# A change to a kernel

A Trainium2 kernel in raw Bass. Each change is traced through the code before it is run; then its result is given, and at the end why.

## The inputs

From the reference program:

~~~python
D_MODEL = 1024
BATCH = 1
SEQ = 256
DEPTH = 1
EPS = 1e-5
HYENA_WIDTH = D_MODEL // 2
SHORT_CONV = 3
FILTER_EMB_DIM = 17
FILTER_BANDS = (FILTER_EMB_DIM - 1) // 2
FILTER_HIDDEN = 64
DECAY_TARGET = 1e-2
FAST_DECAY_PCT = 0.3
SLOW_DECAY_PCT = 1.5
ATTN_HEADS = 4
ATTN_HEAD_DIM = 64
ATTN_V_DIM = 2 * ATTN_HEAD_DIM
ATTN_WIDTH = ATTN_HEADS * ATTN_V_DIM
Q_BLOCK = 128
N_BRANCHES = 2
IN_COLS = 3 * HYENA_WIDTH + 3 * ATTN_WIDTH + N_BRANCHES * D_MODEL
N_EXPERTS = 32
TOP_K = 4
D_EXPERT = D_MODEL
SWIGLU_LIMIT = 7.0
SWIGLU_ALPHA = 1.702
EXPERT_BLOCK = 256
kernel_name = "hybrid_hyena_diffattn_moe_adaln"
~~~

The reference program's inputs, by name, type and shape:

~~~text
x: float32 [1, 256, 1024]
c: float32 [1, 1024]
w_ada: float32 [1, 1024, 6144]
b_ada: float32 [1, 6144]
norm_mix_g: float32 [1, 1024]
w_in: float32 [1, 1024, 5120]
b_in: float32 [1, 5120]
hy_conv_w: float32 [1, 3, 1536]
hy_conv_b: float32 [1, 1536]
filt_w1: float32 [1, 17, 64]
filt_b1: float32 [1, 64]
filt_w2: float32 [1, 64, 64]
filt_b2: float32 [1, 64]
filt_w3: float32 [1, 64, 64]
filt_b3: float32 [1, 64]
filt_w4: float32 [1, 64, 1024]
filt_freq: float32 [1, 64]
hy_d_skip: float32 [1, 512]
lambda_qk: float32 [1, 4, 64]
attn_subln_g: float32 [1, 128]
w_hy_out: float32 [1, 512, 1024]
w_attn_out: float32 [1, 512, 1024]
w_mix_out: float32 [1, 1024, 1024]
norm_ffn_g: float32 [1, 1024]
w_router: float32 [1, 1024, 32]
b_router: float32 [1, 32]
w_gate_up: float32 [1, 32, 1024, 2048]
b_gate_up: float32 [1, 32, 2048]
w_down: float32 [1, 32, 1024, 1024]
b_down: float32 [1, 32, 1024]
final_norm_g: float32 [1024]
~~~

## The kernel

This version passes the check below. Parts that the changes do not touch are left out, as marked.

~~~python
import math
from contextlib import ExitStack
import concourse.bass as bass
from concourse import mybir
F32 = mybir.dt.float32
I32 = mybir.dt.int32
U32 = mybir.dt.uint32
ALU = mybir.AluOpType
ACT = mybir.ActivationFunctionType
AX = mybir.AxisListType
P = 128
D = 1024
L = 256
TT = L // P
KD = D // P
HW = 512
CT = HW // P
HEADS = 4
E = 32
TOPK = 4
FE = 1024
SLOTS = 64
ITEMS = 48
EXTRA = ITEMS - E
EPS = 1e-5
LAM_INIT = 0.2
SLOPES = [2.0 ** (-8.0 * (h + 1) / HEADS) for h in range(HEADS)]
TWO_PI = 2.0 * math.pi
TAB = {}
# ... lines 30 to 34 left out
TABW = _at
# ... lines 36 to 70 left out
def build(nc, a, out):
    with ExitStack() as ctx:
        regions = {}
        top = [0]
        def region(name, words):
            regions[name] = (top[0], words)
            top[0] += words
        for name, words in (
                ("ring", 24576), ("dft", 1024), ("inv", 1024), ("qm", 2048), ("ur", 12 * 258), ("uc", 3072),
                ("kf", 2560), ("x", 2048), ("adr", 1536), ("on", 512), ("xn", 2048), ("ht", 2048),
                ("kt", 1024), ("ve", 1024), ("sc", 1024), ("at", 512), ("ab", 512),
                ("g1b", 1024), ("g2b", 1024), ("gub", 1024),
                ("tab", TABW), ("prm", 128), ("prmT", 128), ("lam", 256), ("bv", 512), ("br", 32),
                ("cs", 256), ("mask", 128), ("modc", 48), ("tiny", 1040)):
            region(name, words)
        arena = ctx.enter_context(nc.sbuf_tensor("arena", [P, top[0]], F32))
        table_i = ctx.enter_context(nc.sbuf_tensor("table_i", [1, 64], I32))
        ps = ctx.enter_context(nc.psum_tensor("ps", [P, 8, 512], F32))
        def at(name, off=0, words=None):
            o, w = regions[name]
            words = w - off if words is None else words
            assert off + words <= w, name
            return arena[:, o + off:o + off + words]
        def tab(name):
            o, w = TAB[name]
            return at("tab", o, w)
        def span(name, off, words):
            o = regions[name][0] + off
            return arena[:, o:o + words]
# ... lines 100 to 102 left out
        NJ, NC = 4, 2
# ... lines 104 to 110 left out
        Y = at("ur", 0, 2048).rearrange("p (f c) -> p f c", f=4)
# ... lines 112 to 138 left out
        cs = at("cs").rearrange("p (k r) -> p k r", k=KD)
        wr = at("lam").rearrange("p (k e) -> p k e", k=KD)
        wr_scaled = at("cs").rearrange("p (k e) -> p k e", k=KD)
        modc = at("modc").rearrange("p (g q j) -> p g q j", g=3, q=4)
# ... lines 143 to 147 left out
        tiny_at = [0]
        def tiny(words):
            o = tiny_at[0]
            tiny_at[0] += words
            return at("tiny", o, words)
        ss, rs, ss4 = tiny(2), tiny(2), tiny(4)
# ... lines 154 to 166 left out
        M = tiny(64).rearrange("p (t e) -> p t e", t=TT)
        G = tiny(64).rearrange("p (t e) -> p t e", t=TT)
# ... lines 169 to 181 left out
        GT = oh_words
        hTp = at("ht", 0, 1024).rearrange("p (k s) -> p k s", k=KD)
        Sel = at("ht", 1024, 256).rearrange("p (t s) -> p t s", t=TT)
        Wt = at("ht", 1280, 256).rearrange("p (t s) -> p t s", t=TT)
        Wtmp = at("ht", 1536, 256).rearrange("p (t s) -> p t s", t=TT)
        Pw = at("ht", 1792, 256).rearrange("p (t q) -> p t q", t=TT)
        actT = tab("dist").rearrange("p (j s) -> p j s", j=4)
        u_sb, s_sb, g_sb = at("kf", 2024, 512), at("g1b", 0, 512), at("g1b", 512, 512)
        t_sb = act_o = u_sb
        mask = at("mask").rearrange("p (i s) -> p i s", i=2)
        fin = at("xn").rearrange("p (t d) -> p t d", t=TT)
        zT = at("sc", 0, 256)
        w1, w2, w3 = at("sc", 256, 64), at("sc", 320, 64), at("sc", 384, 64)
        hid = at("qm", 0, 256)
        ang, turns = at("kt", 0, 256), at("kt", 256, 256)
        C_C, C_BHY, C_BQ, C_BK, C_BG, C_W, C_CB, C_DS, C_SG, C_F = 0, 8, 20, 24, 28, 44, 80, 92, 96, 97
        def col(c, p0=0, p1=P):
            return prmT[p0:p1, c:c + 1]
        def sem(name):
            return ctx.enter_context(nc.semaphore(name))
        names = """tab_in x_in prm_in filt_in decay_in dft_in inv_in ada_in lam_in bv_in br_in wr_in gain_in
# ... lines 203 to 207 left out
            u_ps u_sb v_sb vT_rdy vt_ps vt_sb V_ps Y_rdy yT_ps yhy_rdy lam_a lam_e
            s_ps s_sb negm_rdy exp_done a_rdy aT_ps aT_sb o_ps o_sq on_rdy oT_ps oT_sb
            rb_ps rb_sb pj_ps pj_sb gat_rdy mix_ps x1_rdy x2_rdy x1_sq  x1T_ps bc_sb x1T_dve x1T_act exc_sb
            log_ps top_rdy top_exp m_rdy rank_ps cnt_ps cnt_sb ex_ps g_all gt_ps gt_sb tables sel0_rdy m01_rdy ga0_act ga0_dve
            consumed tr_done sc_done ga_done pt_done
            g_rdy sig_rdy act_rdy actT_rdy y_rdy ga_sb pt_sb sel_rdy wt_rdy mask_rdy
            sc_tile fin_sq fin_rdy dve_step act_step dve_loop pool_step""".split()
        S = {n: sem(n) for n in names}
        s_front = [sem(f"front_in{j}") for j in range(6)]
        s_slot = [sem(f"slot_in{k}") for k in range(11)]
        s_last = [sem(f"last_down_in{c}") for c in range(4)]
        pj_bank = (0, 1, 4, 5)
        class Steps:
            def __init__(self, eng, s, base=0):
                self.eng, self.s, self.base, self.n = eng, s, base, 0
            def __call__(self, ins):
                ins.then_inc(self.s, 1)
                self.n += 1
                self.eng.wait_ge(self.s, self.base + self.n)
            def start(self, ins):
                ins.then_inc(self.s, 1)
                self.n += 1
        def sig(eng, ins, name, value):
            ins.then_inc(S[name], 1)
            eng.wait_ge(S[name], value)
# ... lines 233 to 253 left out
        def block_view(b):
            kind = b[0]
            k = {"ada": 2, "in": 8, "hy": 4, "att": 4, "mix": 4}[kind]
            return ring[where[b] % 6].rearrange("p (k n) -> p k n", k=k)
        w_gu, w_dn = a["w_gate_up"], a["w_down"]
        in8, in9, hy, att, mix0, mix1 = (ring[where[b] % 6] for b in blocks[-6:])
        slots = [in8, span("dft", 0, 4096), in9, hy, att, span("ur", 4096, 4096), span("kt", 0, 4096), mix0, mix1,
                 span("ur", 0, 4096), span("x", 0, 4096)]
        NS = len(slots)
        A0, DA, B0, DB, PAIR = 0, NJ, NJ + NC, 2 * NJ + NC, 2 * (NJ + NC)
        FIXED = E // 2 - 1
        fixed_slot = [(PAIR * FIXED + i) % NS for i in range(DB)]
        uses_before = [sum(n % NS == k for n in range(PAIR * FIXED)) for k in range(NS)]
        def place(p, i):
            if isinstance(p, int):
                n = PAIR * p + i
                return slots[n % NS], s_slot[n % NS], 16 * (n // NS + 1)
            k = fixed_slot[i]
            return slots[k], s_slot[k], p * 16 + 16 * (uses_before[k] + 1 - FIXED)
        def piece(c):
            return slots[fixed_slot[DA + c // 2]][:, 2048 * (c % 2):2048 * (c % 2 + 1)]
        def used(p, i):
            return p * PAIR + i
        fgB = slots[fixed_slot[A0]][:, 0:D]
        junk = slots[fixed_slot[A0 + 1]][:, 0:2048]
        block = ctx.enter_context(nc.Block())
        @block.sync
        def _(sp):
            def wait_used(b):
                kind, i, j = b
                if kind == "ada":
# ... lines 285 to 302 left out
            for n, b in enumerate(blocks):
# ... lines 304 to 308 left out
                elif n == 2:
                    sp.dma_start(dft, a["t_dft"].rearrange("(t p) f -> p t f", p=P)).then_inc(S["dft_in"], 16)
            def gate_up(place_, expert, j):
                dst, landed, _ = place_
                src = w_gu[expert, j] if isinstance(expert, int) else w_gu[bass.ds(expert, 1), j]\
                    .rearrange("o p n -> p (o n)")
                sp.dma_start(dst, src).then_inc(landed, 16)
            def down(place_, expert, c):
                dst, landed, _ = place_
                src = w_dn[expert, c] if isinstance(expert, int) else w_dn[bass.ds(expert, 1), c]\
                    .rearrange("o p n -> p (o n)")
                sp.dma_start(dst, src).then_inc(landed, 16)
            wait_used(blocks[-6])
            gate_up(place(0, 0), 0, 0)
# ... lines 323 to 340 left out
            down(place(0, DB), 1, 0)
            def free(p, i):
                sp.wait_ge(S["consumed"], used(p, i - NS + 1))
            def pair_of(p, e_a, e_b):
                for j in range(NJ):
                    free(p, A0 + j)
                    gate_up(place(p, A0 + j), e_a, j)
                for c in range(NC):
                    if isinstance(p, int):
                        free(p, DA + c)
                    else:
                        sp.wait_ge(S["consumed"], used(p, c - 1))
                    down(place(p, DA + c), e_a, c)
                for j in range(NJ):
                    free(p, B0 + j)
                    gate_up(place(p, B0 + j), e_b, j)
                if isinstance(p, int):
                    for c in range(NC):
                        free(p, DB + c)
                        down(place(p, DB + c), e_b, c)
                else:
                    for c in range(4):
                        sp.wait_ge(S["consumed"], used(p, DA + c // 2 + 1))
                        sp.dma_start(piece(c), w_dn[bass.ds(e_b, 1), c // 2, :, 2048 * (c % 2):2048 * (c % 2 + 1)]
                                     .rearrange("o p n -> p (o n)")).then_inc(s_last[c], 16)
            def expert_of(index):
                return sp.value_load(table_i[0:1, bass.ds(index, 1)], min_val=0, max_val=E - 1)
            free(0, DB + 1)
            down(place(0, DB + 1), 1, 1)
            for p in range(1, FIXED):
                pair_of(p, 2 * p, 2 * p + 1)
            sp.wait_ge(S["tables"], 2)
            n_pairs = sp.value_load(table_i[0:1, 48:49], min_val=E // 2, max_val=ITEMS // 2)
            with sp.Fori(FIXED, n_pairs) as p:
                pair_of(p, expert_of(p * 2), expert_of(p * 2 + 1))
            q = sp.value_load(table_i[0:1, 49:50], min_val=E // 2 - 1, max_val=ITEMS // 2 - 1)
            sp.wait_ge(S["consumed"], used(q, DA))
            sp.dma_start(fgB, a["final_norm_g"][:].partition_broadcast(P)).then_inc(S["fg_in"], 16)
            for t in range(TT):
                for h in range(2):
                    sp.wait_ge(S["fin_rdy"], 2 * t + h + 1)
                    sp.dma_start(out[0, t * P:(t + 1) * P, 512 * h:512 * (h + 1)], fin[:, t, 512 * h:512 * (h + 1)])\
                        .then_inc(S["out_done"], 16)
            sp.wait_ge(S["out_done"], 16 * TT * 2)
        @block.gpsimd
        def _(pool):
            nc.gpsimd.memset(prm, 0.0).then_inc(S["prm_zero"], 1)
            pool.wait_ge(S["filt_sb"], TT)
            pool.wait_ge(S["kB_ps"], 2)
            nc.gpsimd.memset(uraw[:, :, 0:1], 0.0).then_inc(S["pad_zero"], 1)
            nc.gpsimd.memset(uraw[:, :, 257:258], 0.0).then_inc(S["pad_zero"], 1)
        @block.tensor
        def _(pe):
            mm = pe.matmul
            def bank(b, n=512, o=0):
                return ps[:, b, o:o + n]
            def front_in(b):
                n = where[b]
                pe.wait_ge(s_front[n % 6], 16 * (n // 6 + 1))
                return block_view(b)
# ... lines 401 to 403 left out
            pe.wait_ge(S["filt_in"], 16 * 5)
            mm(ps[0:64, 0, 0:256], w1[0:17, :], zT[0:17, :], start=True, stop=True).then_inc(S["f1_ps"], 1)
            pe.wait_ge(S["hid_1"], 1)
            mm(ps[0:64, 1, 0:256], w2[0:64, :], hid[0:64, :], start=True, stop=True).then_inc(S["f2_ps"], 1)
            pe.wait_ge(S["hid_2"], 1)
            mm(ps[0:64, 2, 0:256], w3[0:64, :], hid[0:64, :], start=True, stop=True).then_inc(S["f3_ps"], 1)
            def ada_first(b, js):
                for j in js:
# ... lines 412 to 425 left out
            def ada_cols(g, b):
                for j in range(4):
                    last = pe.transpose(bank(b, 128, j * 128), adr[g][:, j * P:(j + 1) * P], ident)
                return last
# ... lines 430 to 439 left out
            for s in range(2):
                for t in range(TT):
                    mm(bank(4 + 2 * s + t), hid[0:64, t * P:(t + 1) * P], w4[0:64, s * HW:(s + 1) * HW],
                       start=True, stop=True).then_inc(S["f4_ps"], 1)
            ada_first(3, (1,))
            pe.wait_ge(S["xn_rdy"], 1)
# ... lines 446 to 614 left out
            def mixed(t, c0, n, k):
                return mm(bank(7 if c0 == 768 else 2 * t + c0 // 512, n), merged[:, k, t * P:(t + 1) * P],
                          mix[k // 4][:, k % 4, c0:c0 + n], start=(k == 0), stop=(k == KD - 1), skip_group_check=True)
# ... lines 618 to 665 left out
            def add_x1(t, h):
                mm(bank(2 * t + h), ident, x1[:, t, h * 512:(h + 1) * 512], start=True, stop=False, skip_group_check=True)
# ... lines 668 to 677 left out
            pe.wait_ge(S["gub_in"], 32)
            pe.wait_ge(S["mask_rdy"], 1)
            biases(0)
            add_x1(1, 0)
# ... lines 682 to 698 left out
            def expert_sums():
                pe.wait_ge(S["cnt_sb"], 2)
                mm(bank(1, 48, 384), cntT2[0:E, :], tri[0:E, 0:48], start=True, stop=True).then_inc(S["ex_ps"], 1)
            def gather(p):
                pe.wait_ge(S["sel_rdy"], p + 1)
                for half in range(2):
                    b = 7 - half
                    if half and isinstance(p, int) and p == 1:
                        pe.wait_ge(S["gt_sb"], 1)
                    for kk in range(4):
                        k = 4 * half + kk
                        for t in range(TT):
                            last = mm(bank(b, 128, kk * 128), xn[:, t, k * P:(k + 1) * P], Sel[:, t, :],
                                      start=(t == 0), stop=(t == TT - 1))
                    last.then_inc(S["ga_done"], 1)
            def gate_up_block(p, s, j):
                w, landed, count = place(p, (B0 if s else A0) + j)
                pe.wait_ge(landed, count)
                for kk in range(2):
                    k = 2 * j + kk
                    for b in range(2):
                        for h in range(2):
                            o = kk * 2048 + b * 1024 + h * 512
                            last = mm(ps[64 * h:64 * h + 64, 4 + b, :], hTp[:, k, s * 64:(s + 1) * 64],
                                      w[:, o:o + 512], start=False, stop=(k == KD - 1))
                last.then_inc(S["consumed"], 1)
            def gate_up(p, s):
                biases(s)
                for j in range(NJ):
                    gate_up_block(p, s, j)
            def act_transpose():
                for j in range(4):
                    last = pe.transpose(bank(7, 128, j * 128), act_o[:, j * P:(j + 1) * P], ident)
                last.then_inc(S["tr_done"], 1)
            def down(pieces):
                n = KD // len(pieces)
                for c, (rows, landed, count) in enumerate(pieces):
                    pe.wait_ge(landed, count)
                    for qq in range(n):
                        q = n * c + qq
                        lhs = actT[:, q % 4, (q // 4) * 64:(q // 4) * 64 + 64]
                        for h in range(2):
                            last = mm(ps[64 * h:64 * h + 64, 6, :], lhs,
                                      rows[:, qq * D + h * 512:qq * D + (h + 1) * 512],
                                      start=(q == 0), stop=(q == 7))
                    if q % 4 == 3:
                        last.then_inc(S["consumed"], 1)
            def scatter(stop):
                for t in range(TT):
                    for h in range(2):
                        last = mm(bank(2 * t + h), Pw[:, t, :], y[:, h * 512:(h + 1) * 512],
                                  start=False, stop=stop, skip_group_check=True)
                    if stop and t < TT - 1:
                        last.then_inc(S["sc_tile"], 1)
                last.then_inc(S["sc_done"], 1)
            def place_weights():
                for t in range(TT):
                    last = pe.transpose(bank(7, 128, t * 128), Wt[:, t, :], ident)
                last.then_inc(S["pt_done"], 1)
            pe.wait_ge(S["sel0_rdy"], 1)
            gather0(0, 0)
            gather0(0, 1)
            pe.wait_ge(S["sel_rdy"], 1)
            gather0(1, 0).then_inc(S["ga_done"], 1)
            gather0(1, 1).then_inc(S["ga_done"], 1)
            for j in range(NJ):
                if j % 2:
# ... lines 766 to 769 left out
                if j < 2:
                    gather0(0, j + 2)
                    gather0(1, j + 2).then_inc(S["ga_done"], 1)
                if j == 0:
                    counts()
# ... lines 775 to 783 left out
            def down_bias():
                pe.wait_ge(S["gt_sb"], 1)
                pe.wait_ge(S["bd_sb"], 1)
                for t in range(TT):
                    for h in range(2):
                        mm(bank(2 * t + h), GT[64:64 + E, t * P:(t + 1) * P], b_down[64:64 + E, h * 512:(h + 1) * 512],
                           start=False, stop=False, skip_group_check=True)
            def down_a(p):
                pe.wait_ge(S["act_rdy"], p * 2 + 1)
                act_transpose()
                pe.wait_ge(S["actT_rdy"], p * 2 + 1)
                down([place(p, DA + c) for c in range(NC)])
            def gate_up_b(p):
                gate_up(p, 1)
                pe.wait_ge(S["y_rdy"], p * 2 + 1)
                if isinstance(p, int) and p == 0:
                    expert_weights_turned()
                gather(p + 1)
            def down_b(p):
                pe.wait_ge(S["ga_sb"], p * 2 + 1)
                pe.wait_ge(S["act_rdy"], p * 2 + 2)
                act_transpose()
                pe.wait_ge(S["actT_rdy"], p * 2 + 2)
                pe.wait_ge(S["wt_rdy"], p + 1)
                place_weights()
                pe.wait_ge(S["ga_sb"], p * 2 + 2)
                if isinstance(p, int):
                    down([place(p, DB + c) for c in range(NC)])
                else:
                    down([(piece(c), s_last[c], p * 16 + 16 * (1 - FIXED)) for c in range(4)])
            down_a(0)
            gate_up_b(0)
            down_b(0)
            def pair_of(p):
                pe.wait_ge(S["mask_rdy"], p + 1)
                gate_up(p, 0)
                pe.wait_ge(S["y_rdy"], p * 2)
                pe.wait_ge(S["pt_sb"], p)
                scatter(False)
                down_a(p)
                gate_up_b(p)
                down_b(p)
            for p in range(1, FIXED):
                pair_of(p)
            down_bias()
            pe.wait_ge(S["tables"], 2)
            n_pairs = pe.value_load(table_i[0:1, 48:49], min_val=E // 2, max_val=ITEMS // 2)
            with pe.Fori(FIXED, n_pairs) as p:
                pair_of(p)
            pe.wait_ge(S["y_rdy"], n_pairs * 2)
            pe.wait_ge(S["pt_sb"], n_pairs)
            scatter(True)
        @block.scalar
        def _(act):
            A = nc.scalar.activation
            step = Steps(act, S["act_step"])
            for dst, name in ((zT[0:17, :], a["t_z"]), (w1[0:17, :], a["filt_w1"][0]), (w2[0:64, :], a["filt_w2"][0]),
                              (w3[0:64, :], a["filt_w3"][0]), (w4[0:64, :], a["filt_w4"][0])):
                act.dma_start(dst, name).then_inc(S["filt_in"], 16)
            act.dma_start(x, a["x"][0].rearrange("(t p) d -> p t d", p=P)).then_inc(S["x_in"], 16)
            for q in range(4):
# ... lines 845 to 859 left out
            def sine(n):
                act.wait_ge(S[f"ang_{n}"], 1)
                A(hid[0:64, :], ang[0:64, :], ACT.Sin).then_inc(S[f"hid_{n}"], 1)
# ... lines 863 to 865 left out
            for t in range(TT):
                A(xn[:, t, :], x[:, t, :], ACT.Square, accum_out=ss[:, t:t + 1]).then_inc(S["x_sq"], 1)
            bias_rows(1)
            bias_rows(2)
# ... lines 870 to 950 left out
            def row_squares(t, h, ready):
# ... lines 952 to 954 left out
                A(squares, x1[:, t, 512 * h:512 * (h + 1)], ACT.Square,
                  accum_out=ss4[:, 2 * t + h:2 * t + h + 1]).then_inc(S["x1_sq"], 1)
            def columns_in(t, half):
                act.wait_ge(S["x1T_ps"], 1 + t + half * t)
                A(hT[:, 4 * half:4 * half + 4, t * P:(t + 1) * P],
                  ps[:, 5, :].rearrange("p (k t) -> p k t", k=4), ACT.Copy).then_inc(S["x1T_act"], 1)
            row_squares(0, 0, 1)
            row_squares(0, 1, 2)
# ... lines 963 to 966 left out
            for n in range(2):
                act.wait_ge(S["ga_done"], 2 * n + 1)
                for c in range(2):
                    k = 4 * n + c
                    last = A(hTp[:, k, :], ps[:, 7, (2 * n + c) * P:(2 * n + c + 1) * P], ACT.Identity, scale=gs2(k), bias=sh2(k))
                last.then_inc(S["ga0_act"], 1)
            act.wait_ge(S["top_rdy"], 1)
            A(gexp, gexp, ACT.Exp).then_inc(S["top_exp"], 1)
            def sigmoid(i):
                act.wait_ge(S["g_rdy"], i + 1)
                A(s_sb, g_sb, ACT.Sigmoid, scale=1.702).then_inc(S["sig_rdy"], 1)
            def act_copy(i):
                act.wait_ge(S["tr_done"], i + 1)
                A(actT.rearrange("p j s -> p (j s)"), ps[:, 7, :], ACT.Copy).then_inc(S["actT_rdy"], 1)
            def gathered_half(p, half):
                act.wait_ge(S["ga_done"], p * 2 + (half + 3))
                for kk in range(4):
                    k = 4 * half + kk
                    last = A(hTp[:, k, :], ps[:, 7 - half, kk * P:(kk + 1) * P], ACT.Identity,
                             scale=gs2(k), bias=sh2(k))
                last.then_inc(S["ga_sb"], 1)
            def gathered(p):
                for half in range(2):
                    gathered_half(p, half)
            def pair_of(p):
                sigmoid(p * 2)
                act_copy(p * 2)
                sigmoid(p * 2 + 1)
                if isinstance(p, int) and p == 0:
                    act.wait_ge(S["gt_ps"], 1)
                    A(GT[64:64 + E, :], ps[0:E, 6, 0:256], ACT.Copy).then_inc(S["gt_sb"], 1)
                gathered(p + 1)
                act_copy(p * 2 + 1)
            pair_of(0)
            act.wait_ge(S["tables"], 2)
            n_pairs = act.value_load(table_i[0:1, 48:49], min_val=E // 2, max_val=ITEMS // 2)
            with act.Fori(1, n_pairs) as p:
                pair_of(p)
            for t in range(TT):
                if t < TT - 1:
                    act.wait_ge(S["sc_tile"], t + 1)
                else:
                    act.wait_ge(S["sc_done"], n_pairs)
                for h in range(2):
                    A(junk[:, 512 * (2 * t + h):512 * (2 * t + h + 1)], ps[:, 2 * t + h, :], ACT.Square,
                      accum_out=ss4[:, 2 * t + h:2 * t + h + 1]).then_inc(S["fin_sq"], 1)
        @block.vector
        def _(v):
            V = nc.vector
            step = Steps(v, S["dve_step"])
            def rstd1(dst, src, n, done=None):
                m, t = nwt[:, 0:1], nwt[:, 4:5]
                step(V.tensor_scalar(m, src, -0.5 / n, -0.5 * EPS, ALU.mult, ALU.add))
                step(V.tensor_scalar(dst.bitcast(I32), m.bitcast(I32), -0.5, float(0x5F3759DF - 1077936128), ALU.mult, ALU.add))
                for n in range(3):
                    step(V.scalar_tensor_tensor(t, dst, m, dst, ALU.mult, ALU.mult))
                    last = V.scalar_tensor_tensor(dst, t, 1.5, dst, ALU.add, ALU.mult)
                    if n < 2 or done is None:
                        step(last)
                if done is not None:
                    last.then_inc(done, 1)
            def rstd_start(dst, src, n):
                w = dst.shape[1]
                m = nwt[:, 0:w]
                step(V.tensor_scalar(m, src, 1.0 / n, EPS, ALU.mult, ALU.add))
                step(V.tensor_scalar(dst.bitcast(I32), m.bitcast(I32), -0.5, float(0x5F3759DF), ALU.mult, ALU.add))
            def rstd_round(dst, done=None):
                w = dst.shape[1]
                m, t = nwt[:, 0:w], nwt[:, 4:4 + w]
# ... lines 1036 to 1040 left out
                else:
                    last.then_inc(done, 1)
            def rstd(dst, src, n, done=None):
                rstd_start(dst, src, n)
                rstd_round(dst)
                rstd_round(dst)
                rstd_round(dst, done)
# ... lines 1048 to 1065 left out
            step(V.tensor_tensor(cb, at("cs", 0, 8), prmT[:, C_C:C_C + 8], ALU.mult))
# ... lines 1067 to 1194 left out
            def head_squares(t):
                v.wait_ge(S["o_sq"], t + 1)
                step(V.tensor_reduce(oss, at("bv").rearrange("p (h e) -> p h e", h=HEADS), AX.X, ALU.add))
# ... lines 1198 to 1252 left out
            def rows_of(p):
                src = ohI[:, bass.ds(p * 2, 2)] if not isinstance(p, int) else ohI[:, 2 * p:2 * p + 2]
                V.tensor_copy(mask, src.unsqueeze(2).to_broadcast([P, 2, SLOTS])).then_inc(S["mask_rdy"], 1)
# ... lines 1256 to 1313 left out
            columns_gathered(0)
            def blocks_beyond(dst, cnt, tmp, signal=None):
                step(V.tensor_scalar(dst, cnt, 64.0, None, ALU.is_gt))
                for n, edge in enumerate((128.0, 192.0)):
# ... lines 1318 to 1325 left out
            def positions():
# ... lines 1327 to 1336 left out
                step(V.tensor_reduce(pk, pos_k, AX.X, ALU.add))
            def activate(i, done, st):
                v.wait_ge(S["consumed"], done)
                sig(v, V.tensor_scalar(g_sb, ps[:, 4, :], 7.0, None, ALU.min), "g_rdy", i + 1)
                st(V.tensor_scalar(u_sb, ps[:, 5, :], 7.0, -7.0, ALU.min, ALU.max))
                st(V.scalar_tensor_tensor(t_sb, u_sb, 1.0, g_sb, ALU.add, ALU.mult))
                v.wait_ge(S["sig_rdy"], i + 1)
                V.tensor_tensor(act_o, t_sb, s_sb, ALU.mult).then_inc(S["act_rdy"], 1)
            def select(st):
                for k in range(TOPK):
                    for t in range(TT):
                        s = pk[:, k, t:t + 1]
                        if k == 0:
                            ins = V.tensor_scalar(Sel[:, t, :], iota, s, None, ALU.is_equal)
                        else:
                            ins = V.scalar_tensor_tensor(Sel[:, t, :], iota, s, Sel[:, t, :], ALU.is_equal, ALU.add)
                        st(ins)
                for t in range(TT):
                    ins = V.tensor_scalar(Sel[:, t, :], Sel[:, t, :], rs[:, t:t + 1], None, ALU.mult)
                    if t == TT - 1:
                        ins.then_inc(S["sel_rdy"], 1)
                    else:
                        st(ins)
            def weigh(st):
                for k in range(TOPK):
                    for t in range(TT):
                        dst = Wt if k == 0 else Wtmp
                        st(V.tensor_scalar(dst[:, t, :], iota, pk[:, k, t:t + 1], gk[:, k, t:t + 1],
                                           ALU.is_equal, ALU.mult))
                    if k == TOPK - 1:
                        V.tensor_tensor(Wt, Wt, Wtmp, ALU.add).then_inc(S["wt_rdy"], 1)
                    elif k:
                        st(V.tensor_tensor(Wt, Wt, Wtmp, ALU.add))
            def advance(st):
                st(V.tensor_scalar(pk, pk, -128.0, None, ALU.add))
            def y_copy(done, s):
                v.wait_ge(S["consumed"], done)
                for h in range(2):
                    last = V.tensor_tensor(y[64 * s:64 * s + 64, 512 * h:512 * (h + 1)], ps[64 * h:64 * h + 64, 6, :],
                                           gate2B[64 * h:64 * h + 64, 512 * h:512 * (h + 1)], ALU.mult)
                last.then_inc(S["y_rdy"], 1)
            def placed(p):
                v.wait_ge(S["pt_done"], p + 1)
                V.tensor_copy(Pw.rearrange("p t q -> p (t q)"), ps[:, 7, 0:256]).then_inc(S["pt_sb"], 1)
            v.wait_ge(S["ex_ps"], 1)
            sig(v, V.tensor_copy(exc, ps[:, 1, 384:432]), "exc_sb", 1)
            positions()
# ... lines 1384 to 1389 left out
            def expert_weights():
                for k in range(TOPK):
                    g2 = gk[:, k, :].unsqueeze(2).to_broadcast([P, TT, E])
                    if k == 0:
                        sig(v, V.tensor_tensor(G, oh[:, 0, :, :], g2, ALU.mult), "g_all", 1)
                    else:
                        step(V.tensor_tensor(wrk, oh[:, k, :, :], g2, ALU.mult))
                        sig(v, V.tensor_tensor(G, G, wrk, ALU.add), "g_all", k + 1)
            def item_tables():
                step(V.tensor_tensor(cmpI, inc.unsqueeze(1).to_broadcast([P, EXTRA, E]),
                                     tab("item")[:, 0:EXTRA].unsqueeze(2).to_broadcast([P, EXTRA, E]), ALU.is_le))
                step(V.tensor_reduce(ef[:, E:ITEMS], cmpI, AX.X, ALU.add))
                step(V.tensor_scalar(ef[:, E:ITEMS], ef[:, E:ITEMS], float(E - 1), None, ALU.min))
                step(V.memset(ohI[:, ITEMS:ITEMS + 2], 0.0))
                step(V.tensor_scalar(ohI[:, E:ITEMS], ef[:, E:ITEMS], lane, None, ALU.is_equal))
                step(V.tensor_scalar(tmpe[:, 0:8], tab("odd"), exc[:, 40:41], None, ALU.is_le))
                step(V.tensor_reduce(pairs_f[:, 0:1], tmpe[:, 0:8], AX.X, ALU.add))
                step(V.tensor_scalar(pairs_f[:, 0:1], pairs_f[:, 0:1], float(E // 2), None, ALU.add))
                sig(v, V.tensor_copy(table_i[0:1, 0:ITEMS], ef[0:1, :]), "tables", 1)
                for n in range(1, 3):
                    step(V.tensor_scalar(pairs_f[:, n:n + 1], pairs_f[:, 0:1], -float(n), None, ALU.add))
                sig(v, V.tensor_copy(table_i[0:1, 48:51], pairs_f[0:1, 0:3]), "tables", 2)
            def down_bias_scaled():
                v.wait_ge(S["bc_sb"], 4)
                v.wait_ge(S["bd_in"], 16)
                sig(v, V.tensor_tensor(b_down[64:64 + E, :], b_down[64:64 + E, :], gate2B[64:64 + E, :], ALU.mult), "bd_sb", 1)
            def pair_of(p, st):
                if isinstance(p, int):
                    activate(0, used(0, DA), st)
                else:
                    y_copy(used(p, 0), 1)
                    activate(p * 2, used(p, DA), st)
                    v.wait_ge(S["pt_done"], p)
                weigh(st)
                v.wait_ge(S["wt_rdy"], p + 1)
                advance(st)
                v.wait_ge(S["ga_done"], p * 2 + 4)
                select(st)
                if not isinstance(p, int):
                    v.wait_ge(S["sc_done"], p)
                y_copy(used(p, B0), 0)
                if isinstance(p, int):
                    expert_weights()
                    item_tables()
                activate(p * 2 + 1, used(p, DB), st)
                rows_of(p + 1)
                placed(p)
            pair_of(0, step)
            down_bias_scaled()
            v.wait_ge(S["tables"], 2)
            n_pairs = v.value_load(table_i[0:1, 48:49], min_val=E // 2, max_val=ITEMS // 2)
            PER = 2 * 2 + (TOPK * TT + TOPK - 2) + 1 + (TOPK * TT + 1)
            with v.Fori(1, n_pairs) as p:
                st = Steps(v, S["dve_loop"], p * PER - PER)
                pair_of(p, st)
                assert st.n == PER, (st.n, PER)
            y_copy(used(n_pairs, 0), 1)
            v.wait_ge(S["fg_in"], 16)
            for t in range(TT):
                v.wait_ge(S["fin_sq"], 2 * t + 2)
                step(V.tensor_tensor(ss[:, t:t + 1], ss4[:, 2 * t:2 * t + 1], ss4[:, 2 * t + 1:2 * t + 2], ALU.add))
                rstd1(rs[:, t:t + 1], ss[:, t:t + 1], D)
                for h in range(2):
                    V.scalar_tensor_tensor(fin[:, t, 512 * h:512 * (h + 1)], ps[:, 2 * t + h, :], rs[:, t:t + 1],
                                           fgB[:, 512 * h:512 * (h + 1)], ALU.mult, ALU.mult).then_inc(S["fin_rdy"], 1)
def kernel(**inputs):
    import numpy as np
    import concourse.bacc as bacc
    from concourse.bass_utils import run_bass_kernel_spmd
    nc = bacc.Bacc("TRN2", target_bir_lowering=False, num_devices=1, dynamic_dma_scratch_size=1024)
    arrays, aps = {}, {}
    for name, value in list(inputs.items()) + list(host_tables().items()):
        v = np.asarray(value)
        if name == "w_gate_up":
            v = v[0].reshape(E, 4, 2, P, 2 * FE).transpose(0, 1, 3, 2, 4).reshape(E, 4, P, 4 * FE)
        elif name == "w_down":
            v = v[0].reshape(E, 2, 4, P, D).transpose(0, 1, 3, 2, 4).reshape(E, 2, P, 4 * D)
        v = np.ascontiguousarray(v)
        arrays["in_" + name] = v
        aps[name] = nc.dram_tensor("in_" + name, v.shape, mybir.dt.from_np(v.dtype), kind="ExternalInput").ap()
    out = nc.dram_tensor("out_0", (1, L, D), F32, kind="ExternalOutput").ap()
    build(nc, aps, out)
    r = run_bass_kernel_spmd(nc, [arrays], core_ids=[0])
    return r.results[0]["out_0"]
~~~

## The check

Each version is built for the chip and then run in the instruction-level simulator with its race detector on. The run must end, and the outputs must be finite and agree with the reference within bounds. A version can fail by a data race, a semaphore race, a deadlock, NaN or inf, wrong values, a read of memory that it has not written, or a refusal by the build. The simulator fills memory that was never written with NaN and refuses most reads of bytes that still belong to an earlier tile.

## Change 1, to the kernel above

~~~diff
--- before.py
+++ after.py
@@ -81,7 +81,7 @@
                 ("kt", 1024), ("ve", 1024), ("sc", 1024), ("at", 512), ("ab", 512),
                 ("g1b", 1024), ("g2b", 1024), ("gub", 1024),
                 ("tab", TABW), ("prm", 128), ("prmT", 128), ("lam", 256), ("bv", 512), ("br", 32),
-                ("cs", 256), ("mask", 128), ("modc", 48), ("tiny", 1040)):
+                ("cs", 256), ("mask", 128), ("actT2", 512), ("modc", 48), ("tiny", 1040)):
             region(name, words)
         arena = ctx.enter_context(nc.sbuf_tensor("arena", [P, top[0]], F32))
         table_i = ctx.enter_context(nc.sbuf_tensor("table_i", [1, 64], I32))
@@ -186,6 +186,7 @@
         Wtmp = at("ht", 1536, 256).rearrange("p (t s) -> p t s", t=TT)
         Pw = at("ht", 1792, 256).rearrange("p (t q) -> p t q", t=TT)
         actT = tab("dist").rearrange("p (j s) -> p j s", j=4)
+        actT2 = at("actT2").rearrange("p (j s) -> p j s", j=4)
         u_sb, s_sb, g_sb = at("kf", 2024, 512), at("g1b", 0, 512), at("g1b", 512, 512)
         t_sb = act_o = u_sb
         mask = at("mask").rearrange("p (i s) -> p i s", i=2)
@@ -211,7 +212,7 @@
             log_ps top_rdy top_exp m_rdy rank_ps cnt_ps cnt_sb ex_ps g_all gt_ps gt_sb tables sel0_rdy m01_rdy ga0_act ga0_dve
             consumed tr_done sc_done ga_done pt_done
             g_rdy sig_rdy act_rdy actT_rdy y_rdy ga_sb pt_sb sel_rdy wt_rdy mask_rdy
-            sc_tile fin_sq fin_rdy dve_step act_step dve_loop pool_step""".split()
+            sc_part fin_sq fin_rs fin_act fin_rdy loop_y dve_step act_step dve_loop pool_step""".split()
         S = {n: sem(n) for n in names}
         s_front = [sem(f"front_in{j}") for j in range(6)]
         s_slot = [sem(f"slot_in{k}") for k in range(11)]
@@ -262,7 +263,8 @@
         NS = len(slots)
         A0, DA, B0, DB, PAIR = 0, NJ, NJ + NC, 2 * NJ + NC, 2 * (NJ + NC)
         FIXED = E // 2 - 1
-        fixed_slot = [(PAIR * FIXED + i) % NS for i in range(DB)]
+        L_B, L_DA, L_DB = NJ, 2 * NJ, 2 * NJ + NC
+        fixed_slot = [(PAIR * FIXED + i) % NS for i in range(NS)]
         uses_before = [sum(n % NS == k for n in range(PAIR * FIXED)) for k in range(NS)]
         def place(p, i):
             if isinstance(p, int):
@@ -271,11 +273,11 @@
             k = fixed_slot[i]
             return slots[k], s_slot[k], p * 16 + 16 * (uses_before[k] + 1 - FIXED)
         def piece(c):
-            return slots[fixed_slot[DA + c // 2]][:, 2048 * (c % 2):2048 * (c % 2 + 1)]
+            return slots[fixed_slot[0 if c // 2 else L_DB]][:, 2048 * (c % 2):2048 * (c % 2 + 1)]
         def used(p, i):
             return p * PAIR + i
-        fgB = slots[fixed_slot[A0]][:, 0:D]
-        junk = slots[fixed_slot[A0 + 1]][:, 0:2048]
+        fgB = slots[fixed_slot[1]][:, 0:D]
+        junk = slots[fixed_slot[2]][:, 0:2048]
         block = ctx.enter_context(nc.Block())
         @block.sync
         def _(sp):
@@ -346,23 +348,30 @@
                     free(p, A0 + j)
                     gate_up(place(p, A0 + j), e_a, j)
                 for c in range(NC):
-                    if isinstance(p, int):
-                        free(p, DA + c)
-                    else:
-                        sp.wait_ge(S["consumed"], used(p, c - 1))
+                    free(p, DA + c)
                     down(place(p, DA + c), e_a, c)
                 for j in range(NJ):
                     free(p, B0 + j)
                     gate_up(place(p, B0 + j), e_b, j)
-                if isinstance(p, int):
-                    for c in range(NC):
-                        free(p, DB + c)
-                        down(place(p, DB + c), e_b, c)
-                else:
-                    for c in range(4):
-                        sp.wait_ge(S["consumed"], used(p, DA + c // 2 + 1))
-                        sp.dma_start(piece(c), w_dn[bass.ds(e_b, 1), c // 2, :, 2048 * (c % 2):2048 * (c % 2 + 1)]
-                                     .rearrange("o p n -> p (o n)")).then_inc(s_last[c], 16)
+                for c in range(NC):
+                    free(p, DB + c)
+                    down(place(p, DB + c), e_b, c)
+            def looped_pair(p, e_a, e_b):
+                sp.wait_ge(S["loop_y"], p)
+                for j in range(NJ):
+                    free(p, j)
+                    gate_up(place(p, j), e_a, j)
+                for j in range(NJ):
+                    free(p, L_B + j)
+                    gate_up(place(p, L_B + j), e_b, j)
+                for c in range(NC):
+                    free(p, L_DA + c)
+                    down(place(p, L_DA + c), e_a, c)
+                for c in range(4):
+                    if c % 2 == 0:
+                        free(p, L_DB + c // 2)
+                    sp.dma_start(piece(c), w_dn[bass.ds(e_b, 1), c // 2, :, 2048 * (c % 2):2048 * (c % 2 + 1)]
+                                 .rearrange("o p n -> p (o n)")).then_inc(s_last[c], 16)
             def expert_of(index):
                 return sp.value_load(table_i[0:1, bass.ds(index, 1)], min_val=0, max_val=E - 1)
             free(0, DB + 1)
@@ -372,13 +381,13 @@
             sp.wait_ge(S["tables"], 2)
             n_pairs = sp.value_load(table_i[0:1, 48:49], min_val=E // 2, max_val=ITEMS // 2)
             with sp.Fori(FIXED, n_pairs) as p:
-                pair_of(p, expert_of(p * 2), expert_of(p * 2 + 1))
+                looped_pair(p, expert_of(p * 2), expert_of(p * 2 + 1))
             q = sp.value_load(table_i[0:1, 49:50], min_val=E // 2 - 1, max_val=ITEMS // 2 - 1)
-            sp.wait_ge(S["consumed"], used(q, DA))
+            sp.wait_ge(S["consumed"], used(q, NJ))
             sp.dma_start(fgB, a["final_norm_g"][:].partition_broadcast(P)).then_inc(S["fg_in"], 16)
             for t in range(TT):
                 for h in range(2):
-                    sp.wait_ge(S["fin_rdy"], 2 * t + h + 1)
+                    sp.wait_ge(S["fin_rdy" if t else "fin_act"], h + 1)
                     sp.dma_start(out[0, t * P:(t + 1) * P, 512 * h:512 * (h + 1)], fin[:, t, 512 * h:512 * (h + 1)])\
                         .then_inc(S["out_done"], 16)
             sp.wait_ge(S["out_done"], 16 * TT * 2)
@@ -712,7 +721,7 @@
                                       start=(t == 0), stop=(t == TT - 1))
                     last.then_inc(S["ga_done"], 1)
             def gate_up_block(p, s, j):
-                w, landed, count = place(p, (B0 if s else A0) + j)
+                w, landed, count = place(p, (A0, B0 if isinstance(p, int) else L_B)[s] + j)
                 pe.wait_ge(landed, count)
                 for kk in range(2):
                     k = 2 * j + kk
@@ -730,26 +739,26 @@
                 for j in range(4):
                     last = pe.transpose(bank(7, 128, j * 128), act_o[:, j * P:(j + 1) * P], ident)
                 last.then_inc(S["tr_done"], 1)
-            def down(pieces):
+            def down(pieces, act=actT, out_bank=6):
                 n = KD // len(pieces)
                 for c, (rows, landed, count) in enumerate(pieces):
                     pe.wait_ge(landed, count)
                     for qq in range(n):
                         q = n * c + qq
-                        lhs = actT[:, q % 4, (q // 4) * 64:(q // 4) * 64 + 64]
+                        lhs = act[:, q % 4, (q // 4) * 64:(q // 4) * 64 + 64]
                         for h in range(2):
-                            last = mm(ps[64 * h:64 * h + 64, 6, :], lhs,
+                            last = mm(ps[64 * h:64 * h + 64, out_bank, :], lhs,
                                       rows[:, qq * D + h * 512:qq * D + (h + 1) * 512],
                                       start=(q == 0), stop=(q == 7))
                     if q % 4 == 3:
                         last.then_inc(S["consumed"], 1)
-            def scatter(stop):
+            def scattered(t, h, stop):
+                return mm(bank(2 * t + h), Pw[:, t, :], y[:, h * 512:(h + 1) * 512],
+                          start=False, stop=stop, skip_group_check=True)
+            def scatter():
                 for t in range(TT):
                     for h in range(2):
-                        last = mm(bank(2 * t + h), Pw[:, t, :], y[:, h * 512:(h + 1) * 512],
-                                  start=False, stop=stop, skip_group_check=True)
-                    if stop and t < TT - 1:
-                        last.then_inc(S["sc_tile"], 1)
+                        last = scattered(t, h, False)
                 last.then_inc(S["sc_done"], 1)
             def place_weights():
                 for t in range(TT):
@@ -807,10 +816,7 @@
                 pe.wait_ge(S["wt_rdy"], p + 1)
                 place_weights()
                 pe.wait_ge(S["ga_sb"], p * 2 + 2)
-                if isinstance(p, int):
-                    down([place(p, DB + c) for c in range(NC)])
-                else:
-                    down([(piece(c), s_last[c], p * 16 + 16 * (1 - FIXED)) for c in range(4)])
+                down([place(p, DB + c) for c in range(NC)])
             down_a(0)
             gate_up_b(0)
             down_b(0)
@@ -819,20 +825,43 @@
                 gate_up(p, 0)
                 pe.wait_ge(S["y_rdy"], p * 2)
                 pe.wait_ge(S["pt_sb"], p)
-                scatter(False)
+                scatter()
                 down_a(p)
                 gate_up_b(p)
                 down_b(p)
             for p in range(1, FIXED):
                 pair_of(p)
             down_bias()
+            def looped_pair(p):
+                pe.wait_ge(S["mask_rdy"], p + 1)
+                pe.wait_ge(S["y_rdy"], p * 2)
+                gate_up(p, 0)
+                pe.wait_ge(S["pt_sb"], p)
+                scatter()
+                pe.wait_ge(S["act_rdy"], p * 2 + 1)
+                act_transpose()
+                gate_up(p, 1)
+                pe.wait_ge(S["actT_rdy"], p * 2 + 1)
+                gather(p + 1)
+                pe.wait_ge(S["act_rdy"], p * 2 + 2)
+                pe.wait_ge(S["ga_sb"], p * 2 + 1)
+                act_transpose()
+                down([place(p, L_DA + c) for c in range(NC)], actT, 4)
+                pe.wait_ge(S["actT_rdy"], p * 2 + 2)
+                pe.wait_ge(S["wt_rdy"], p + 1)
+                place_weights()
+                pe.wait_ge(S["ga_sb"], p * 2 + 2)
+                down([(piece(c), s_last[c], p * 16 + 16 * (1 - FIXED)) for c in range(4)], actT2, 5)
             pe.wait_ge(S["tables"], 2)
             n_pairs = pe.value_load(table_i[0:1, 48:49], min_val=E // 2, max_val=ITEMS // 2)
             with pe.Fori(FIXED, n_pairs) as p:
-                pair_of(p)
+                looped_pair(p)
+            pe.wait_ge(S["pt_sb"], n_pairs)
+            pe.wait_ge(S["loop_y"], n_pairs)
+            scattered(0, 0, True).then_inc(S["sc_part"], 1)
             pe.wait_ge(S["y_rdy"], n_pairs * 2)
-            pe.wait_ge(S["pt_sb"], n_pairs)
-            scatter(True)
+            for t, h in ((0, 1), (1, 0), (1, 1)):
+                scattered(t, h, True).then_inc(S["sc_part"], 1)
         @block.scalar
         def _(act):
             A = nc.scalar.activation
@@ -975,9 +1004,9 @@
             def sigmoid(i):
                 act.wait_ge(S["g_rdy"], i + 1)
                 A(s_sb, g_sb, ACT.Sigmoid, scale=1.702).then_inc(S["sig_rdy"], 1)
-            def act_copy(i):
+            def act_copy(i, dst=actT):
                 act.wait_ge(S["tr_done"], i + 1)
-                A(actT.rearrange("p j s -> p (j s)"), ps[:, 7, :], ACT.Copy).then_inc(S["actT_rdy"], 1)
+                A(dst.rearrange("p j s -> p (j s)"), ps[:, 7, :], ACT.Copy).then_inc(S["actT_rdy"], 1)
             def gathered_half(p, half):
                 act.wait_ge(S["ga_done"], p * 2 + (half + 3))
                 for kk in range(4):
@@ -997,19 +1026,28 @@
                     A(GT[64:64 + E, :], ps[0:E, 6, 0:256], ACT.Copy).then_inc(S["gt_sb"], 1)
                 gathered(p + 1)
                 act_copy(p * 2 + 1)
+            def looped_pair(p):
+                sigmoid(p * 2)
+                act_copy(p * 2)
+                sigmoid(p * 2 + 1)
+                gathered(p + 1)
+                act_copy(p * 2 + 1, actT2)
             pair_of(0)
+            with act.Fori(1, FIXED) as p:
+                pair_of(p)
             act.wait_ge(S["tables"], 2)
             n_pairs = act.value_load(table_i[0:1, 48:49], min_val=E // 2, max_val=ITEMS // 2)
-            with act.Fori(1, n_pairs) as p:
-                pair_of(p)
+            with act.Fori(FIXED, n_pairs) as p:
+                looped_pair(p)
             for t in range(TT):
-                if t < TT - 1:
-                    act.wait_ge(S["sc_tile"], t + 1)
-                else:
-                    act.wait_ge(S["sc_done"], n_pairs)
                 for h in range(2):
+                    act.wait_ge(S["sc_part"], 2 * t + h + 1)
                     A(junk[:, 512 * (2 * t + h):512 * (2 * t + h + 1)], ps[:, 2 * t + h, :], ACT.Square,
                       accum_out=ss4[:, 2 * t + h:2 * t + h + 1]).then_inc(S["fin_sq"], 1)
+            act.wait_ge(S["fin_rs"], 1)
+            for h in range(2):
+                A(fin[:, 0, 512 * h:512 * (h + 1)], fin[:, 0, 512 * h:512 * (h + 1)], ACT.Copy, scale=rs[:, 0:1])\
+                    .then_inc(S["fin_act"], 1)
         @block.vector
         def _(v):
             V = nc.vector
@@ -1369,11 +1407,13 @@
                         st(V.tensor_tensor(Wt, Wt, Wtmp, ALU.add))
             def advance(st):
                 st(V.tensor_scalar(pk, pk, -128.0, None, ALU.add))
-            def y_copy(done, s):
+            def y_copy(done, s, out_bank=6, first_half=None):
                 v.wait_ge(S["consumed"], done)
                 for h in range(2):
-                    last = V.tensor_tensor(y[64 * s:64 * s + 64, 512 * h:512 * (h + 1)], ps[64 * h:64 * h + 64, 6, :],
+                    last = V.tensor_tensor(y[64 * s:64 * s + 64, 512 * h:512 * (h + 1)], ps[64 * h:64 * h + 64, out_bank, :],
                                            gate2B[64 * h:64 * h + 64, 512 * h:512 * (h + 1)], ALU.mult)
+                    if h == 0 and first_half:
+                        last.then_inc(S[first_half], 1)
                 last.then_inc(S["y_rdy"], 1)
             def placed(p):
                 v.wait_ge(S["pt_done"], p + 1)
@@ -1417,7 +1457,7 @@
                 if isinstance(p, int):
                     activate(0, used(0, DA), st)
                 else:
-                    y_copy(used(p, 0), 1)
+                    y_copy(used(p, 0), 1, 6, "loop_y")
                     activate(p * 2, used(p, DA), st)
                     v.wait_ge(S["pt_done"], p)
                 weigh(st)
@@ -1427,31 +1467,56 @@
                 select(st)
                 if not isinstance(p, int):
                     v.wait_ge(S["sc_done"], p)
-                y_copy(used(p, B0), 0)
+                y_copy(used(p, B0), 0, 6, "loop_y" if isinstance(p, int) else None)
                 if isinstance(p, int):
                     expert_weights()
                     item_tables()
                 activate(p * 2 + 1, used(p, DB), st)
                 rows_of(p + 1)
                 placed(p)
+            def looped_pair(p, st):
+                activate(p * 2, used(p, NJ), st)
+                v.wait_ge(S["pt_done"], p)
+                weigh(st)
+                v.wait_ge(S["wt_rdy"], p + 1)
+                advance(st)
+                v.wait_ge(S["ga_done"], p * 2 + 4)
+                select(st)
+                activate(p * 2 + 1, used(p, L_DA), st)
+                rows_of(p + 1)
+                v.wait_ge(S["sc_done"], p)
+                y_copy(used(p, L_DB), 0, 4)
+                placed(p)
+                y_copy(used(p, PAIR), 1, 5, "loop_y")
             pair_of(0, step)
             down_bias_scaled()
-            v.wait_ge(S["tables"], 2)
-            n_pairs = v.value_load(table_i[0:1, 48:49], min_val=E // 2, max_val=ITEMS // 2)
             PER = 2 * 2 + (TOPK * TT + TOPK - 2) + 1 + (TOPK * TT + 1)
-            with v.Fori(1, n_pairs) as p:
+            with v.Fori(1, FIXED) as p:
                 st = Steps(v, S["dve_loop"], p * PER - PER)
                 pair_of(p, st)
                 assert st.n == PER, (st.n, PER)
-            y_copy(used(n_pairs, 0), 1)
+            y_copy(used(FIXED, 0), 1)
+            v.wait_ge(S["tables"], 2)
+            n_pairs = v.value_load(table_i[0:1, 48:49], min_val=E // 2, max_val=ITEMS // 2)
+            with v.Fori(FIXED, n_pairs) as p:
+                st = Steps(v, S["dve_loop"], p * PER - PER)
+                looped_pair(p, st)
+                assert st.n == PER, (st.n, PER)
             v.wait_ge(S["fg_in"], 16)
-            for t in range(TT):
+            def scaled_by_g(h):
+                v.wait_ge(S["sc_part"], h + 1)
+                step(V.tensor_tensor(fin[:, 0, 512 * h:512 * (h + 1)], ps[:, h, :], fgB[:, 512 * h:512 * (h + 1)], ALU.mult))
+            def final_rstd(t, done=None):
                 v.wait_ge(S["fin_sq"], 2 * t + 2)
                 step(V.tensor_tensor(ss[:, t:t + 1], ss4[:, 2 * t:2 * t + 1], ss4[:, 2 * t + 1:2 * t + 2], ALU.add))
-                rstd1(rs[:, t:t + 1], ss[:, t:t + 1], D)
-                for h in range(2):
-                    V.scalar_tensor_tensor(fin[:, t, 512 * h:512 * (h + 1)], ps[:, 2 * t + h, :], rs[:, t:t + 1],
-                                           fgB[:, 512 * h:512 * (h + 1)], ALU.mult, ALU.mult).then_inc(S["fin_rdy"], 1)
+                rstd1(rs[:, t:t + 1], ss[:, t:t + 1], D, done)
+            scaled_by_g(0)
+            scaled_by_g(1)
+            final_rstd(0, S["fin_rs"])
+            final_rstd(1)
+            for h in range(2):
+                V.scalar_tensor_tensor(fin[:, 1, 512 * h:512 * (h + 1)], ps[:, 2 + h, :], rs[:, 1:2],
+                                       fgB[:, 512 * h:512 * (h + 1)], ALU.mult, ALU.mult).then_inc(S["fin_rdy"], 1)
 def kernel(**inputs):
     import numpy as np
     import concourse.bacc as bacc
~~~

### Trace

1. Hunks in order.
 - Arena: new region `actT2`, 512 words, after `mask`; view `actT2`.
 - Semaphores: `sc_tile` becomes `sc_part`; `fin_rs`, `fin_act` and `loop_y` are new.
 - `fixed_slot` grows to NS = 11 entries, with `L_B, L_DA, L_DB` = 4, 8, 10; `piece`, `fgB` and `junk` move slots.
 - SP: `looped_pair` with a `loop_y` wait; the final-norm load waits `used(q, NJ)`; output waits split over `fin_act`/`fin_rdy`.
 - PE: `down` takes an actT and a bank; new `looped_pair` puts the A product in bank 4 and the B product in bank 5; the last scatter counts `sc_part` per bank.
 - ACT: loop split at FIXED; `act_copy` to `actT2`; final scaling of `fin[:, 0]`.
 - DVE: loop split; `y_copy` takes a bank and a `loop_y` signal; new tail.

2. Slots. PAIR*FIXED = 180 and 180 % 11 = 4, so `fixed_slot` is 4,5,6,7,8,9,10,0,1,2,3. A uses indices 0-3, B 4-7, A's down 8-9; pieces 0,1 use index 10, and pieces 2,3 use index 0 again. Landing counts at p=15 reduce to 16*(uses_before+1), right for the first looped use. Slot 3 and the second use of slot 4 count on `s_last`, where p=15 gives 16. Each later trip adds 16.

3. Does a DMA overwrite weights still being read? PE's `consumed` order in a looped pair is 4 (A), 4 (B), 2 (A down), then 2 from pieces at q=3 and q=7: 12 in all. At p=15, `free(15, i)` waits 170+i, and the previous use of that slot is number 169+i. Pieces 2,3 wait `free(15, 11)` = 181, which is A block 0 consumed. At p=16 `free(16, 0)` is only 182, too weak for slot 4, whose last use is number 191. What then holds the load? `sp.wait_ge(S["loop_y"], p)`.

4. Count `loop_y`: pair 0 gives 1, pairs 1-14 give 14, hence 15; the extra `y_copy(used(FIXED, 0), 1)` gives none. Looped pair 15 makes it 16, after DVE has waited `consumed` >= `used(15, 12)` = 192. All reads of pair 15 are therefore over before pair 16's loads. SP at p=15 needs 15, supplied at the head of pair 14's DVE work, so it is not stuck. The last value is n_pairs, which PE's tail expects.

5. `y_rdy`: 1 after pair 0, 29 after pair 14, 30 after the extra copy. Looped PE at 15 waits 30, so bank 6 is read before `gather(16)` reuses it. Looped pair 15 takes it to 32 = n_pairs*2 when n_pairs is 16; a middle trip, p=18, needs 36 and has it. The minimum of n_pairs is 16, so there is always a trip.

6. Banks 4 and 5. `gate_up(p, 1)` follows `act_rdy` 2p+1, after DVE read both. The A product in bank 4 follows `act_rdy` 2p+2, when DVE has read the B projections. The B product in bank 5 has the same wait behind it. The next pair's bias writes follow `y_rdy` 2(p+1), after both products are read. `biases` is left out; its own waits are not judged.

7. Bank 7. The A transpose follows `pt_sb` p; the gather follows `actT_rdy` 2p+1; the B transpose follows `ga_sb` 2p+1; the placement follows `actT_rdy` 2p+2. At p=15 these are 15, 31, 31, 32. ACT makes `ga_sb` 30 before that pair and 31 with its first half. Each reader is finished before the next writer.

8. `actT` is read by A's down after `actT_rdy` 2p+1; its next write follows a later PE transpose. `actT2` is written by the second `act_copy` and read after `actT_rdy` 2p+2, so it is never read unwritten. `hTp` is rewritten only on `ga_done`, raised after `gate_up(p, 1)`; the Trainium skill states that matmuls complete in program order.

9. Is there a cycle? DVE does A's activation, `weigh`, `select` (needs `ga_done` 2p+4, from the previous gather), then B's activation (needs `consumed` 12p+8). PE reaches 12p+8 without the new selection, and ACT needs only those. `y_copy` waits 12p+10, `placed` waits `pt_done` p+1, the last copy 12p+12: PE produces them in that order. No cycle.

10. `y`, `Pw`, mask. DVE waits `sc_done` p before rewriting `y` and `Pw`; scatter number 15 occurs in looped pair 15. `rows_of(p + 1)` follows `consumed` 12p+8, after the B biases. Steps per looped pair: 4+10+1+9 = 24 = PER, so `dve_loop` continues correctly.

11. Space and operands. Growth is 2 KiB; `TABW` is left out, so no total is formed. `actT2` lies behind every `span`, so no slot moves over it. `scaled_by_g` takes one PSUM and one SBUF input; ACT's `scale=rs[:, 0:1]` is a per-partition pointer, which the engine takes.

12. Tail. `fgB` (slot 5) is loaded after `consumed` q*12+4, beyond its last use q*12+1. `junk` (slot 6) is written after `sc_part`, behind all matmuls that read that slot. `scattered(0, 0)` reads `y[:, 0:512]` after `loop_y`; DVE's concurrent second half writes other columns. `fin_rs` follows both `scaled_by_g` steps, so ACT's in-place scaling sees finished data; SP waits `fin_act` 1, 2, then `fin_rdy` 1, 2.

13. Does anything order the readers of banks 0 and 1? ACT's Square waits `sc_part` 2t+h+1 and reads `ps[:, h, :]` at t=0; DVE's `scaled_by_g(h)` waits `sc_part` h+1 and reads the same bank. Before the change DVE waited on `fin_sq`; now the two reads are unordered. The Trainium skill's PSUM page counts reads against reads of one bank and quadrant as a collision on the chip. Neither instruction changes those bytes, so as a memory race there is no conflicting write, and values computed in order are right. Whether this check reports two reads is not shown.

14. `rstd1(..., done)` leaves its last write unstepped, yet the following `ss` step completes behind it on the in-order queue before `nwt` is rewritten. `fin[:, 1]` reads `rs[:, 1:2]` after a step.

15. Weighing: the slot reuse across looped pairs was the riskiest new access, closed by `sp.wait_ge(S["loop_y"], p)`. The one open item is the simultaneous read of banks 0 and 1, a hazard on silicon but with no writer; a detector of conflicting accesses should let it by. Unseen space comes second. The forecast is a pass, with a bank-conflict report as the main alternative.

Verdict before the run: it passes the check (chance of passing: 66 in 100).

### Result

The version failed with a data race.

~~~text
PsumBankConflict: PSUM bank conflict (core 0): Activation READ(ps) and the earlier DVE READ(ps) both use PSUM bank 0, partitions 0-31, and nothing orders them: the earlier instruction is DVE instruction #935 and engine Activation is only synchronized with DVE instructions through #933.
Prior Instruction I-5560 : DVE TensorTensor wait:S[sc_part]>=1 out=[dt.float32@arena_set+41496:[[56914, 128], [1, 512]]] in=[dt.float32@ps_set:[[4096, 128], [1, 512]], dt.float32@arena_set+32768:[[56914, 128], [1, 512]]] op=AluOpType.mult  update:S[dve_step]++1
Current Instruction I-4349 : ACT Activation wait:S[sc_part]>=1 out=[dt.float32@arena_set+45592:[[56914, 128], [1, 512]], dt.float32@arena_set+55878:[[56914, 128], [1, 1]]] in=[dt.float32@ps_set:[[4096, 128], [1, 512]], 0, 1, 0] func=ActivationFunctionType.Square  update:S[fin_sq]++1
~~~

## Trying a fix

Step 13 found this: ACT I-4349 (Square) and DVE I-5560 (`scaled_by_g(0)`) both wait only `sc_part` >= 1 and read bank 0; `scaled_by_g(1)` repeats the slip in bank 1. Waiting `fin_sq` h + 1 orders both readers and keeps the scaling before `final_rstd(0)`.

~~~diff
--- before.py
+++ after.py
@@ -1505,5 +1505,5 @@
             v.wait_ge(S["fg_in"], 16)
             def scaled_by_g(h):
-                v.wait_ge(S["sc_part"], h + 1)
+                v.wait_ge(S["fin_sq"], h + 1)
                 step(V.tensor_tensor(fin[:, 0, 512 * h:512 * (h + 1)], ps[:, h, :], fgB[:, 512 * h:512 * (h + 1)], ALU.mult))
             def final_rstd(t, done=None):
~~~

ACT raises `fin_sq` to h + 1 only when its read of bank h is over, and that Square had waited for the scatter, so DVE follows both. While DVE reads bank 0 or 1, ACT moves to later banks. ACT needs `fin_rs` only after all four Squares, so no cycle forms, and no count or space changes. The remaining risk is a second fault in the tail, such as the in-place Copy with a pointer scale. Chance of passing: 88 in 100.

The patched version passed the check.

The check reported the pair on bank 0; the patch orders that pair and its twin on bank 1, and the pass shows that the check found no other failure behind them; the patched version was not run on a chip. The patch cures: each DVE read now follows ACT's Square of the same bank. It gives up the overlap of the two reads within each of these banks; the scaling still precedes `final_rstd(0)`. Banks 2 and 3 were already ordered by `S["fin_sq"], 2 * t + 2`.

## Why change 1 failed

The rule that decides is on the Trainium skill's PSUM page: ScalarE and VectorE may not access one bank and quadrant at once, reads against reads included. In the first kernel DVE's wait for `S["fin_sq"], 2 * t + 2` ordered its reads behind ACT's. A chip would be exposed too: the page measured such overlapping reads raising `PSUM_COLLISION` and mostly returning wrong data.

The trace in hindsight. Step 13 found the exact pair, then dismissed it: "as a memory race there is no conflicting write". Step 15 leaned on the same assumption: "a detector of conflicting accesses should let it by". Yet step 13 had itself cited the rule against two simultaneous reads. The equal waits on `sc_part` and the lost `fin_sq` wait were printed, and with that rule they were ground to expect a failure, though the check's list does not name a bank conflict. The clause that values "computed in order are right" does not help on a chip, where the two reads may overlap.

The counts in steps 2, 4 and 10 hold: 180 % 11 = 4, `loop_y` at 15 before the first looped pair, and 24 steps per pair. The patched version passed with these parts unchanged.

To carry over. When a change takes away the order between two engines' accesses to PSUM, check the banks and quadrants that each touches: unordered accesses by two different engines to one bank and quadrant are a conflict, even when both only read.
